# Attention phase: PE warm-up matmuls around the probability transposes, and earlier or later weight-slot conversion on ScalarE and VectorE around QKV and attention

A Trainium2 kernel in raw Bass, reviewed for correctness before it was run.

## The reference

~~~python
import math
import jax, jax.numpy as jnp
from jax import lax
import numpy as np
D_MODEL = 1024
BATCH = 1
SEQ = 512
DEPTH = 2
N_MIXERS = 2
HEAD_DIM = 64
N_HEADS = D_MODEL // HEAD_DIM
N_KV_HEADS = N_HEADS // 4
GROUP = N_HEADS // N_KV_HEADS
Q_DIM = N_HEADS * HEAD_DIM
KV_DIM = N_KV_HEADS * HEAD_DIM
QKV_DIM = Q_DIM + 2 * KV_DIM
WINDOW = 128
BLOCK = 128
ROT_DIM = HEAD_DIM // 4
ROPE_THETA = 500000.0
CONV_CH = D_MODEL
CONV_WIDTH = 31
D_FF = 2816
FFN_RES_WEIGHT = 0.5
NORM_EPS = 1e-6
LN_EPS = 1e-5
N_ATTN_LAYERS = (DEPTH + 1) // 2
N_CONV_LAYERS = DEPTH // 2
kernel_name = "hybrid_swa_sink_conformer_conv_macaron"
def rms_norm(x, g):
    xf = x.astype(jnp.float32)
    y = xf * lax.rsqrt(jnp.mean(xf * xf, axis=-1, keepdims=True) + NORM_EPS)
    return (y * g.astype(jnp.float32)).astype(x.dtype)
def layer_norm(x, g, b):
    xf = x.astype(jnp.float32)
    mu = jnp.mean(xf, axis=-1, keepdims=True)
    xc = xf - mu
    var = jnp.mean(xc * xc, axis=-1, keepdims=True)
    y = xc * lax.rsqrt(var + LN_EPS) * g.astype(jnp.float32) + b.astype(jnp.float32)
    return y.astype(x.dtype)
def swiglu(h, w_in, w_out):
    gu = h @ w_in
    gate, up = gu[..., :D_FF], gu[..., D_FF:]
    return (jax.nn.silu(gate) * up) @ w_out
def rope_tables(seq_len):
    pos = jnp.arange(seq_len, dtype=jnp.float32)
    inv_freq = ROPE_THETA ** (-jnp.arange(0, ROT_DIM, 2, dtype=jnp.float32) / ROT_DIM)
    ang = pos[:, None] * inv_freq[None, :]
    return jnp.cos(ang), jnp.sin(ang)
def apply_partial_rope(x, cos, sin):
    half = ROT_DIM // 2
    shape = (1, x.shape[1]) + (1,) * (x.ndim - 3) + (half,)
    c, s = cos.reshape(shape), sin.reshape(shape)
    xr = x[..., :ROT_DIM].astype(jnp.float32)
    x1, x2 = xr[..., :half], xr[..., half:]
    rot = jnp.concatenate([x1 * c - x2 * s, x2 * c + x1 * s], axis=-1).astype(x.dtype)
    return jnp.concatenate([rot, x[..., ROT_DIM:]], axis=-1)
def sliding_window_sink_attention(h, w_qkv, b_qkv, w_o, b_o, sinks, cos, sin):
    B, S, _ = h.shape
    nb = S // BLOCK
    qkv = h @ w_qkv + b_qkv
    q = qkv[..., :Q_DIM].reshape(B, S, N_KV_HEADS, GROUP, HEAD_DIM)
    k = qkv[..., Q_DIM:Q_DIM + KV_DIM].reshape(B, S, N_KV_HEADS, HEAD_DIM)
    v = qkv[..., Q_DIM + KV_DIM:].reshape(B, S, N_KV_HEADS, HEAD_DIM)
    q = apply_partial_rope(q, cos, sin)
    k = apply_partial_rope(k, cos, sin)
    qb = q.reshape(B, nb, BLOCK, N_KV_HEADS, GROUP, HEAD_DIM)
    kb = k.reshape(B, nb, BLOCK, N_KV_HEADS, HEAD_DIM)
    vb = v.reshape(B, nb, BLOCK, N_KV_HEADS, HEAD_DIM)
    k_prev = jnp.concatenate([jnp.zeros_like(kb[:, :1]), kb[:, :-1]], axis=1)
    v_prev = jnp.concatenate([jnp.zeros_like(vb[:, :1]), vb[:, :-1]], axis=1)
    kw = jnp.concatenate([k_prev, kb], axis=2)
    vw = jnp.concatenate([v_prev, vb], axis=2)
    scale = 1.0 / math.sqrt(HEAD_DIM)
    scores = jnp.einsum('bnqhgd,bnkhd->bnhgqk', qb, kw,
                        preferred_element_type=jnp.float32) * scale
    q_pos = jnp.arange(BLOCK)[:, None] + BLOCK
    k_pos = jnp.arange(2 * BLOCK)[None, :]
    diff = q_pos - k_pos
    band = (diff >= 0) & (diff < WINDOW)
    first = (jnp.arange(nb) == 0)[:, None, None] & (k_pos < BLOCK)[None]
    valid = band[None] & ~first
    scores = jnp.where(valid[None, :, None, None], scores, -1e30)
    sink = jnp.broadcast_to(
        sinks.astype(jnp.float32).reshape(1, 1, N_KV_HEADS, GROUP, 1, 1),
        scores.shape[:-1] + (1,))
    probs = jax.nn.softmax(jnp.concatenate([scores, sink], axis=-1), axis=-1)[..., :-1]
    out = jnp.einsum('bnhgqk,bnkhd->bnqhgd', probs.astype(vw.dtype), vw)
    out = out.reshape(B, S, Q_DIM)
    return out @ w_o + b_o
def conformer_conv_module(h, w_pw1, b_pw1, w_dw, b_dw, ln_g, ln_b, w_pw2, b_pw2):
    a = h @ w_pw1 + b_pw1
    u = a[..., :CONV_CH] * jax.nn.sigmoid(a[..., CONV_CH:])
    y = lax.conv_general_dilated(
        u, w_dw[:, None, :].astype(u.dtype), window_strides=(1,),
        padding=[(CONV_WIDTH - 1, 0)],
        dimension_numbers=('NWC', 'WIO', 'NWC'),
        feature_group_count=CONV_CH) + b_dw
    y = jax.nn.silu(layer_norm(y, ln_g, ln_b))
    return y @ w_pw2 + b_pw2
def setup_inputs(seed: int = 0) -> dict:
    key = jax.random.key(seed)
    ks = jax.random.split(key, 20)
    def nrm(k, shape, scale):
        return jax.random.normal(k, shape, jnp.float32) * scale
    na, nc = N_ATTN_LAYERS, N_CONV_LAYERS
    return {
        "x": nrm(ks[0], (BATCH, SEQ, D_MODEL), 1.0),
        "norm_pre": 1.0 + nrm(ks[1], (DEPTH, 3, D_MODEL), 0.05),
        "norm_post": 1.0 + nrm(ks[2], (DEPTH, 3, D_MODEL), 0.05),
        "w_ffn_in": nrm(ks[3], (DEPTH, 2, D_MODEL, 2 * D_FF), D_MODEL ** -0.5),
        "w_ffn_out": nrm(ks[4], (DEPTH, 2, D_FF, D_MODEL), D_FF ** -0.5),
        "attn_w_qkv": nrm(ks[5], (na, D_MODEL, QKV_DIM), D_MODEL ** -0.5),
        "attn_b_qkv": nrm(ks[6], (na, QKV_DIM), 0.02),
        "attn_w_o": nrm(ks[7], (na, Q_DIM, D_MODEL), Q_DIM ** -0.5),
        "attn_b_o": nrm(ks[8], (na, D_MODEL), 0.02),
        "attn_sinks": nrm(ks[9], (na, N_HEADS), 0.5),
        "conv_w_pw1": nrm(ks[10], (nc, D_MODEL, 2 * CONV_CH), D_MODEL ** -0.5),
        "conv_b_pw1": nrm(ks[11], (nc, 2 * CONV_CH), 0.02),
        "conv_w_dw": nrm(ks[12], (nc, CONV_WIDTH, CONV_CH), CONV_WIDTH ** -0.5),
        "conv_b_dw": nrm(ks[13], (nc, CONV_CH), 0.02),
        "conv_ln_g": 1.0 + nrm(ks[14], (nc, CONV_CH), 0.05),
        "conv_ln_b": nrm(ks[15], (nc, CONV_CH), 0.02),
        "conv_w_pw2": nrm(ks[16], (nc, CONV_CH, D_MODEL), CONV_CH ** -0.5),
        "conv_b_pw2": nrm(ks[17], (nc, D_MODEL), 0.02),
    }
def reference(x, norm_pre, norm_post, w_ffn_in, w_ffn_out,
              attn_w_qkv, attn_b_qkv, attn_w_o, attn_b_o, attn_sinks,
              conv_w_pw1, conv_b_pw1, conv_w_dw, conv_b_dw, conv_ln_g, conv_ln_b,
              conv_w_pw2, conv_b_pw2):
    h = x
    cos, sin = rope_tables(x.shape[1])
    for i in range(DEPTH):
        f = swiglu(rms_norm(h, norm_pre[i, 0]), w_ffn_in[i, 0], w_ffn_out[i, 0])
        h = h + FFN_RES_WEIGHT * rms_norm(f, norm_post[i, 0])
        t = rms_norm(h, norm_pre[i, 1])
        j = i // N_MIXERS
        if i % N_MIXERS == 0:
            t = sliding_window_sink_attention(t, attn_w_qkv[j], attn_b_qkv[j], attn_w_o[j],
                                              attn_b_o[j], attn_sinks[j], cos, sin)
        else:
            t = conformer_conv_module(t, conv_w_pw1[j], conv_b_pw1[j], conv_w_dw[j],
                                      conv_b_dw[j], conv_ln_g[j], conv_ln_b[j],
                                      conv_w_pw2[j], conv_b_pw2[j])
        h = h + rms_norm(t, norm_post[i, 1])
        f = swiglu(rms_norm(h, norm_pre[i, 2]), w_ffn_in[i, 1], w_ffn_out[i, 1])
        h = h + FFN_RES_WEIGHT * rms_norm(f, norm_post[i, 2])
    return h
_drawn_inputs = setup_inputs
def setup_inputs(seed=0):
    import zlib
    import numpy as np
    out = dict(_drawn_inputs(seed))
    spreads = {}
    factors = {'attn_sinks': 3.917, 'conv_b_pw1': 4.851, 'conv_ln_b': 5.182, 'conv_b_pw2': 3.273}
    for name, (base, spread) in spreads.items():
        noise = np.random.default_rng([zlib.crc32(name.encode()), seed]).standard_normal(out[name].shape)
        drawn = base * np.exp(spread * noise) if base else spread * noise
        out[name] = __import__('jax').numpy.asarray(drawn.astype(out[name].dtype))
    for name, factor in factors.items():
        out[name] = (out[name] * factor).astype(out[name].dtype)
    return out
~~~

## The kernel before

This version passed the check below.

Parts that the change does not touch are left out, as marked.

~~~python
from contextlib import ExitStack
import numpy as np
import concourse.bass as bass
from concourse import mybir
F32 = mybir.dt.float32
F32R = mybir.dt.float32r
BF16 = mybir.dt.bfloat16
ALU = mybir.AluOpType
ACT = mybir.ActivationFunctionType
AX = mybir.AxisListType
P = 128
D = 1024
T = 512
KD = D // P
FF = 2816
KF = FF // P
FFN_GROUPS = (8, 8, 6)
HEADS, KV, HD = 16, 4, 64
GROUP = HEADS // KV
ROT, THETA = HD // 4, 500000.0
NB = T // P
CW = 31
RING = 4
BLK = 8
SLOT = BLK * P
EPS, LN_EPS = 1e-6, 1e-5
PH = 4
NT = T // PH
GC = P // PH
GROUPS = P // GC
SHIFTS = (CW - 2 + PH) // PH + 1
PAD = SHIFTS - 1
TAPS = SHIFTS * PH
EARLY = 4
SUBS = 6
HALF_WEIGHT = (0, 2, 3, 5)
FFN_SLOTS = 2 * KF + KD * len(FFN_GROUPS)
QKV_SLOTS, DOWN_SLOTS, PW1_SLOTS = 12, KD, 2 * KD
FFN0 = 0
QKV = FFN0 + FFN_SLOTS
WO = QKV + QKV_SLOTS
FFN1 = WO + DOWN_SLOTS
FFN2 = FFN1 + FFN_SLOTS
PW1 = FFN2 + FFN_SLOTS
PW2 = PW1 + PW1_SLOTS
FFN3 = PW2 + DOWN_SLOTS
SLOTS = FFN3 + FFN_SLOTS
# ... lines 48 to 53 left out
N_COLS = _at
# ... lines 55 to 57 left out
def build_program(nc, stream, xT, cols_in, rope_c, rope_s, perm_in, ident_in, ident_b_in, mask_in, taps_in, conv_in,
                  u_dram, z_dram, outT):
    ctx = ExitStack()
    with ctx:
        def sb(name, shape, dt=F32):
            return ctx.enter_context(nc.sbuf_tensor(name, shape, dt))
        def sem(name):
            return ctx.enter_context(nc.semaphore(name))
# ... lines 66 to 71 left out
        G, U = sb("gate_tmp", [P, 2, T]), sb("up_tmp", [P, 2, T])
# ... lines 73 to 83 left out
        V = sb("V", [P, NB + 1, KV * HD])
# ... lines 85 to 111 left out
        bank = [ctx.enter_context(nc.psum_tensor(f"bank{i}", [P, T], F32)) for i in range(8)]
        STAT, BCAST = bank[4], bank[5]
# ... lines 114 to 130 left out
        s_dve = sem("vector_chain")
        s_qb, s_perm, s_rope = sem("qk_biased"), sem("qk_permuted"), sem("qk_rotated")
        s_v = sem("v_ready")
        s_qk, s_m, s_exp, s_p = sem("scores_ready"), sem("max_ready"), sem("exp_done"), sem("probs_ready")
        s_t, s_ta, s_tb = sem("probs_transposed"), sem("probT_prev"), sem("probT_own")
        s_pv, s_ohi, s_o = sem("pv_done"), sem("o_hi_ready"), sem("o_ready")
# ... lines 137 to 243 left out
        CONSTS = 7 * 16
        @block.tensor
        def _(pe):
# ... lines 247 to 250 left out
            def x_block(s, k, last=KD - 1):
                return mm3(bank[s][:, :], (blk(w_hi, s, k), blk(w_lo, s, k)), (x_hi[:, k, :], x_lo[:, k, :]),
                           k == 0, k == last)
            def keep_warm(count):
                for _ in range(count):
                    nc.tensor.matmul(bank[7][:, :], ident_b[:, :], mask[:, 0, :], start=True, stop=True)
# ... lines 257 to 325 left out
            def post_stat(sub):
# ... lines 327 to 330 left out
                add_columns(ss, True, False)
                keep_warm(5)
                pe.wait_ge(s_fsq, KD * (sub + 1))
                add_columns(sq[:, 1, :], False, True).then_inc(s_stat, 1)
                keep_warm(5)
                pe.wait_ge(s_diag, 2 * sub + 2)
                pe.wait_ge(s_rpre, sub + 1)
                broadcast().then_inc(s_bc, 1)
                if sub < SUBS - 1:
                    keep_warm(10)
            def ffn(n0, index, sub):
                n, q = n0, KF * index
                for g, chunks in enumerate(FFN_GROUPS):
                    if g == 0:
                        first_body(n, sub)
                        bodies(n + RING, 2 * chunks - RING)
                    else:
                        bodies(n, 2 * chunks)
                    n += 2 * chunks
                    down(n, chunks, lambda k, q=q: (s_a, q + k + 1))
                    n += KD
                    q += chunks
                post_stat(sub)
            def qkv(n0, sub):
                first_body(n0, sub)
                pe.wait_ge(s_const, CONSTS)
                def permute(c):
                    pe.wait_ge(s_qb, c + 1)
                    if c >= 2:
                        pe.wait_ge(s_rope, c - 1)
                    src = kT[:, c, P:P + T] if c < 2 else qT[:, c - 2, :]
                    nc.tensor.matmul(bank[6 + c % 2][:, :], perm[:, :], src, start=True, stop=True
                                     ).then_inc(s_perm, 1)
                after = {4: (0, 1), 5: (2, 3), 6: (4, 5), 7: (6,), 8: (7,), 9: (8,)}
                for c in range(RING, 10):
                    body(n0 + c, c % RING)
                    for j in after[c]:
                        permute(j)
                for half in range(2):
                    n, s = n0 + 10 + half, 2 + half
                    pe.wait_ge(s_lo, n + 1)
                    for t in (2, 3, 0, 1):
                        if half == 0:
                            pe.wait_ge(s_evac, n0 + {2: 7, 3: 8, 0: 9, 1: 10}[t])
                        for kk in range(4):
                            k = 4 * half + kk
                            w = blk(w_hi, s, kk, 2 * P), blk(w_lo, s, kk, 2 * P)
                            tok = slice(t * P, (t + 1) * P)
                            last = mm3(bank[t][:, 0:2 * P], (x_hi[:, k, tok], x_lo[:, k, tok]), w,
                                       k == 0, k == KD - 1)
                    last.then_inc(s_mm, 1)
                    if half == 0:
                        permute(9)
                        scores(0)
            def scores(t):
                n, cp = divmod(t, 4)
                if t < 4:
                    pe.wait_ge(s_rope, 2 + 2 * (cp + 1))
                if t == 0:
                    pe.wait_ge(s_zeros, 2)
                    pe.wait_ge(s_rpre, 2)
                if t == 1:
                    pe.wait_ge(s_evac, QKV + QKV_SLOTS)
                if t >= 2:
                    pe.wait_ge(s_exp, t - 1)
                for b in range(2):
                    out = bank[(4, 0)[t % 2] + b]
                    nc.tensor.matmul(out[:, :], ident_b[:, :], mask[:, min(n, 1), :], start=True, stop=False)
                    for cc in range(2):
                        c, half = 2 * cp + cc, slice(b * HD, (b + 1) * HD)
                        last = nc.tensor.matmul(out[:, cc * 2 * P:(cc + 1) * 2 * P],
                                                qT[half, c, n * P:(n + 1) * P],
                                                kT[half, c // GROUP, n * P:(n + 2) * P],
                                                start=False, stop=(cc == 1))
                last.then_inc(s_qk, 1)
            def attention():
                def transposes(t):
                    pe.wait_ge(s_p, t + 1)
                    if t == 0:
                        pe.wait_ge(s_rope, 10)
                    if t:
                        pe.wait_ge(s_ta, t)
                        pe.wait_ge(s_tb, t)
                    for kb in range(2):
                        for j in range(4):
                            last = nc.tensor.transpose(bank[6 + kb][:, j * P:(j + 1) * P],
                                                       prob[t % 2][:, j, kb * P:(kb + 1) * P], ident[:, :])
                    last.then_inc(s_t, 1)
                def values(t):
                    n, cp = divmod(t, 4)
                    kc = cp // 2
                    pe.wait_ge(s_ta, t + 1)
                    pe.wait_ge(s_tb, t + 1)
                    if t == 0:
                        pe.wait_ge(s_v, 2)
                    if t >= 2:
                        pe.wait_ge(s_o, t - 1)
                    for b in range(2):
                        for kb in range(2):
                            kv = 2 * kc + b
                            last = nc.tensor.matmul(bank[2 + t % 2][b * HD:(b + 1) * HD, 0:2 * P],
                                                    V[:, n + kb, kv * HD:(kv + 1) * HD],
                                                    probT[t % 2][:, kb, b * 2 * P:(b + 1) * 2 * P],
                                                    start=(kb == 0), stop=(kb == 1))
                    last.then_inc(s_pv, 1)
                def out_product(k0, k1):
                    for k in range(k0, k1):
                        if k == 0:
                            pe.wait_ge(s_exp, steps)
                        if k % 2 == 0:
                            pe.wait_ge(s_o, steps - 4 + k // 2 + 1)
                        for s in range(2):
                            if k == 0:
                                pe.wait_ge(s_lo, WO + s + 1)
                            last = mm3(bank[s][:, :], (blk(w_hi, s, k), blk(w_lo, s, k)),
                                       (a_hi[:, k, :], a_lo[:, k, :]), k == 0, k == KD - 1)
                            if k == KD - 1:
                                last.then_inc(s_mm, 1)
                def whole_product(n, s):
                    pe.wait_ge(s_lo, n + 1)
                    pe.wait_ge(s_evac, n + (1 - RING))
                    for k in range(KD):
                        last = mm3(bank[s][:, :], (blk(w_hi, s, k), blk(w_lo, s, k)),
                                   (a_hi[:, k, :], a_lo[:, k, :]), k == 0, k == KD - 1)
                    last.then_inc(s_mm, 1)
                steps = 4 * NB
                transposes(0)
                scores(1)
                scores(2)
                for t in range(1, steps):
                    if t + 2 < steps:
                        scores(t + 2)
                    values(t - 1)
                    transposes(t)
                    if t == steps - 2:
                        out_product(0, 2)
                    if t == steps - 1:
                        out_product(2, 4)
                values(steps - 1)
                out_product(4, KD)
                for s in (2, 3):
                    whole_product(WO + s, s)
                with pe.Fori(1, KD // RING) as i:
                    for s in range(RING):
                        whole_product(RING * i + (WO + s), s)
            def convolution(n0, sub):
                def convolve(j):
                    pe.wait_ge(s_ug[j % 2], 16 * (j // 2 + 1))
                    if j == 0:
                        pe.wait_ge(s_zeros, 4)
                    if j >= 2:
                        pe.wait_ge(s_zg, j - 1)
                    for g in range(GROUPS):
                        pe.wait_ge(s_mat, GROUPS * j + g + 1)
                        for m in range(SHIFTS):
                            last = nc.tensor.matmul(bank[6 + j % 2][:, g * NT:(g + 1) * NT],
                                                    mats[g][:, m, :, :].rearrange("p c q -> p (c q)"),
                                                    ug[:, j % 2, g, m:m + NT], start=(m == 0), stop=(m == PAD))
                        last.then_inc(s_cv, 1)
                def sum_groups(out, src, first, last):
                    for g in range(GROUPS):
                        ins = nc.tensor.matmul(out[:, 0:NT], same_q, src[:, g, :], start=(first and g == 0),
                                               stop=(last and g == GROUPS - 1))
                    return ins
                def sum_early():
                    pe.wait_ge(s_rpre, sub + 1)
                    for j in range(EARLY):
                        pe.wait_ge(s_zg, j + 1)
                        last = sum_groups(BCAST, zg[j], j == 0, j == EARLY - 1)
                    last.then_inc(s_m0mm, 1)
                def sum_rest(j):
                    pe.wait_ge(s_zc, j + 1)
                    sum_groups(BCAST, zg[j % 4], j == EARLY, j == KD - 1).then_inc(s_dlmm, 1)
                def sum_squares(j):
                    if j == 0:
                        pe.wait_ge(s_root, 2 * sub + 1)
                    pe.wait_ge(s_zsq, j + 1)
                    sum_groups(STAT, zsq[j % 3], j == 0, j == KD - 1).then_inc(s_sqmm, 1)
                first_body(n0, sub)
                for j in range(2, KD - 2):
                    body(n0 + 2 * j, 2 * j % RING)
                    body(n0 + 2 * j + 1, (2 * j + 1) % RING)
                    convolve(j - 2)
                body(n0 + 12, 0)
                sum_early()
                body(n0 + 13, 1)
                convolve(4)
                body(n0 + 14, 2)
                convolve(5)
                for j in range(3):
# ... lines 521 to 532 left out
            def layer_norm():
                keep_warm(3)
                pe.wait_ge(s_dldiag, 1)
                nc.tensor.matmul(bank[6][:, :], ones[:, :], dl_diag, start=True, stop=True).then_inc(s_lbc, 1)
# ... lines 537 to 560 left out
        def _(act):
            def next_slot(n, s, turn):
                act.wait_ge(s_raw[s], 16 * turn + 32)
                act.wait_ge(s_mm, n + 1)
# ... lines 565 to 571 left out
                if stat_count > 1:
                    act.wait_ge(s_diag, stat_count - 1)
                nc.scalar.activation(root_col[:, :], STAT[:, 0:NB], ACT.Sqrt, bias=eps[:, 0:1], scale=1.0 / D
                                     ).then_inc(s_root, 1)
            def keep_r_pre(sub):
                act.wait_ge(s_bc, 2 * sub + 1)
                nc.scalar.activation(r_pre[:, :], BCAST[:, :], ACT.Copy).then_inc(s_rpre, 1)
            def sqrt_table():
                nc.scalar.activation(tiny[:, 0:1], eps[:, 0:1], ACT.Sqrt)
            def pair_steps(n, s, turn, q, chunk, first=False):
                if not first:
                    next_slot(n, s, turn)
                act.wait_ge(s_evac, n + 1)
                g = G[:, (s // 2) % 2, :]
                nc.scalar.activation(g, g, ACT.Silu).then_inc(s_act, 1)
                act.wait_ge(s_prod, q + 1)
                nc.scalar.activation(a_hi[:, chunk, :], U[:, (s // 2) % 2, :], ACT.Copy).then_inc(s_ahi, 1)
                next_slot(n + 1, s + 1, turn)
            def down(n0, last_of=None):
                if last_of is None:
                    with act.Fori(0, KD // RING) as i:
                        for s in range(RING):
                            next_slot(RING * i + (n0 + s), s, i + n0 // RING)
                    return
                sqrt_table()
                for m in range(KD):
                    n, s = n0 + m, m % RING
                    if n + RING < SLOTS and m < KD - 1:
                        next_slot(n, s, n // RING)
                    act.wait_ge(s_evac, n + 1)
                    if m >= 3:
                        act.wait_ge(s_facc, (KD - 2) * last_of + m - 2)
                    nc.scalar.activation(ss[:, :] if m == 0 else sq[:, m % 2, :], f[:, m, :], ACT.Square
                                         ).then_inc(s_fsq, 1)
            def boundary(sub, n0):
                root_of(2 * sub + 2)
                if sub == SUBS - 1:
                    return
                next_slot(n0 - 1, RING - 1, n0 // RING - 1)
                for k in range(KD):
                    act.wait_ge(s_h, KD * sub + k + 1)
                    x_chunk(sub + 1, k)
                root_of(2 * sub + 3)
                next_slot(n0, 0, n0 // RING)
                keep_r_pre(sub + 1)
            def ffn(n0, index, sub):
                n, q = n0, KF * index
                for g, chunks in enumerate(FFN_GROUPS):
                    if g == 0:
                        for p in range(2):
                            pair_steps(n + 2 * p, 2 * p, n // RING, q + p, p, first=(p == 0))
                    with act.Fori(1 if g == 0 else 0, 2 * chunks // RING) as i:
                        for p in range(2):
                            pair_steps(RING * i + (n + 2 * p), 2 * p, i + n // RING, 2 * i + (q + p),
                                       bass.ds(2 * i + p, 1))
                    n += 2 * chunks
                    down(n, sub if g == len(FFN_GROUPS) - 1 else None)
                    n += KD
                    q += chunks
                boundary(sub, n0 + FFN_SLOTS)
            def qkv(n0):
                for c in range(QKV_SLOTS):
                    n, s = n0 + c, c % RING
                    if 1 <= c <= 10:
                        act.wait_ge(s_evac, n)
                        dst = kT[:, c - 1, P:P + T] if c <= 2 else qT[:, c - 3, :]
                        nc.scalar.activation(dst, G[:, (c - 1) % 2, :], ACT.Identity, bias=col("b_qk", c - 1)
                                             ).then_inc(s_qb, 1)
                    if c == QKV_SLOTS - 1:
                        exps(0)
                    if c:
                        next_slot(n, s, n // RING)
            def exps(t):
                act.wait_ge(s_m, t + 1)
                if t >= 2:
                    act.wait_ge(s_t, t - 1)
                for b in range(2):
                    for cc in range(2):
                        j = 2 * b + cc
                        nc.scalar.activation(prob[t % 2][:, j, :],
                                             bank[(4, 0)[t % 2] + b][:, cc * 2 * P:(cc + 1) * 2 * P], ACT.Exp,
                                             bias=neg_m[:, t % 2, j:j + 1], scale=HD ** -0.5,
                                             accum_out=row_sum[:, t % 2, j:j + 1])
                nc.scalar.activation(sink_e[:, t % 2, :], sink_in[:, t % 2, :], ACT.Exp).then_inc(s_exp, 1)
            def attention():
                def copy_prev(t):
                    act.wait_ge(s_t, t + 1)
                    if t >= 2:
                        act.wait_ge(s_pv, t - 1)
                    nc.scalar.activation(probT[t % 2][:, 0, :], bank[6][:, :], ACT.Copy).then_inc(s_ta, 1)
                def out_hi(t):
                    n, cp = divmod(t, 4)
                    act.wait_ge(s_pv, t + 1)
                    nc.scalar.activation(a_hi[:, 2 * cp:2 * cp + 2, n * P:(n + 1) * P],
                                         bank[2 + t % 2][:, 0:2 * P].rearrange("p (c q) -> p c q", c=2), ACT.Copy
                                         ).then_inc(s_ohi, 1)
                steps = 4 * NB
                for t in range(steps):
                    if t + 1 < steps:
                        exps(t + 1)
                    if t:
                        out_hi(t - 1)
                    copy_prev(t)
                out_hi(steps - 1)
            def conv(n0):
                def square(j):
                    act.wait_ge(s_zc, j + 1)
                    if j >= 3:
                        act.wait_ge(s_sqmm, j - 2)
                    nc.scalar.activation(zsq[j % 3], zg[j % 4], ACT.Square).then_inc(s_zsq, 1)
                for j in range(KD):
                    for e in range(2):
                        n = n0 + 2 * j + e
                        if n > n0:
                            next_slot(n, n % RING, n // RING)
                        if (j, e) == (KD - 1, 0):
                            act.wait_ge(s_u, KD - 1)
                            for i in range(3):
                                square(i)
                    act.wait_ge(s_evac, n + 1)
                    g = G[:, j % 2, :]
                    nc.scalar.activation(g, g, ACT.Sigmoid, bias=col("b_pw1", KD + j)).then_inc(s_sig, 1)
                sqrt_table()
                for j in range(3, KD):
                    square(j)
                act.wait_ge(s_var, 1)
                nc.scalar.activation(std[:, :], var[:, :], ACT.Sqrt, bias=eps[:, 1:2]).then_inc(s_lroot, 1)
                nc.scalar.activation(tiny[:, 1:2], eps[:, 0:1], ACT.Silu)
                for m in range(KD):
                    act.wait_ge(s_z, m + 1)
                    nc.scalar.activation(f[:, m, :].rearrange("p (n q) -> p q n", q=PH),
                                         y[:, m, :].rearrange("p (q n) -> p q n", q=PH), ACT.Silu,
                                         bias=col("ln_b", m), scale=col("ln_g", m)).then_inc(s_zact, 1)
                    act.wait_ge(s_zact, m + 1)
# ... lines 706 to 718 left out
            root_of(1)
            next_slot(0, 0, 0)
            keep_r_pre(0)
            ffn(FFN0, 0, 0)
            qkv(QKV)
            attention()
            down(WO, 1)
            boundary(1, FFN1)
            ffn(FFN1, 1, 2)
# ... lines 728 to 733 left out
        def _(dve):
            chain = [0]
            def link(ins):
                chain[0] += 1
                ins.then_inc(s_dve, 1)
                dve.wait_ge(s_dve, chain[0])
            def next_slot(n, s):
                dve.wait_ge(s_hi, n + RING + 1)
                nc.vector.tensor_tensor(w_lo[:, s, :], raw[:, s, :], w_hi[:, s, :].bitcast(F32), ALU.subtract
# ... lines 743 to 767 left out
            def pair_steps(n, s, q, chunk, rpre, first=False):
                p = (s // 2) % 2
                if not first:
                    next_slot(n, s)
                scale_to(G[:, p, :], s, n, rpre)
                scale_to(U[:, p, :], s + 1, n + 1)
# ... lines 774 to 777 left out
                nc.vector.tensor_tensor(a_lo[:, chunk, :], U[:, p, :], a_hi[:, chunk, :].bitcast(F32), ALU.subtract
                                        ).then_inc(s_a, 1)
                next_slot(n + 1, s + 1)
            def evacuate(n, s, m, how):
                dve.wait_ge(s_mm, n + 1)
# ... lines 783 to 794 left out
            def down(n0, how, last_of=None):
                if last_of is None:
                    with dve.Fori(0, KD // RING) as i:
                        for s in range(RING):
                            n = RING * i + (n0 + s)
                            next_slot(n, s)
                            evacuate(n, s, bass.ds(RING * i + s, 1), how)
                    return
                for m in range(KD):
# ... lines 804 to 807 left out
                    if n + RING < SLOTS and m < KD - 1:
                        next_slot(n, s)
            def boundary(sub, n0):
                invert(2 * sub + 2)
                if sub < SUBS - 1:
                    next_slot(n0 - 1, RING - 1)
                dve.wait_ge(s_bc, 2 * sub + 2)
                def normalise(k):
# ... lines 816 to 829 left out
                if not last:
                    x_lo_of(sub + 1, KD - 1)
                    invert(2 * sub + 3)
                    next_slot(n0, 0)
            def ffn(n0, index, sub):
                n, q = n0, KF * index
# ... lines 836 to 848 left out
            def qkv(n0):
                dve.wait_ge(s_const, CONSTS)
                def rotate(c):
# ... lines 852 to 854 left out
                    link(nc.vector.tensor_tensor(U[:, 1, :], x, rc[:, :], ALU.mult))
                    nc.vector.tensor_tensor(x, U[:, 0, :], U[:, 1, :], ALU.add).then_inc(s_rope, 1)
                    dve.wait_ge(s_rope, c + 1)
                after = {4: (0, 1), 5: (2, 3), 6: (4, 5), 7: (6,), 8: (7,), 9: (8,), 10: (9,)}
                for c in range(QKV_SLOTS):
                    n, s = n0 + c, c % RING
                    if c == QKV_SLOTS - 1:
                        maxima(0)
                        normalise(0)
                    elif c:
                        next_slot(n, s)
                    if c < 10:
                        if c >= 2:
                            dve.wait_ge(s_qb, c - 1)
                        scale_to(G[:, c % 2, :], s, n, 2)
                    for j in after.get(c, ()):
                        rotate(j)
                dve.wait_ge(s_mm, n0 + QKV_SLOTS)
                for t in range(NB):
                    nc.vector.scalar_tensor_tensor(out=V[:, t + 1, :], in0=bank[t][:, 0:2 * P],
                                                   scalar=r_col[:, t:t + 1],
                                                   in1=cols[:, COLS["b_v"]:COLS["b_v"] + 2 * P],
                                                   op0=ALU.mult, op1=ALU.add).then_inc(s_evac if t < 2 else s_v, 1)
            def maxima(t):
                n, cp = divmod(t, 4)
                i = t % 2
                sinks = cols[:, COLS["sinks"] + 4 * cp:COLS["sinks"] + 4 * cp + 4]
                dve.wait_ge(s_qk, t + 1)
                if t >= 2:
                    dve.wait_ge(s_exp, t - 1)
                for b in range(2):
                    ins = nc.vector.reduce_max(mx[:, i, 2 * b:2 * b + 2],
                                               bank[(4, 0)[i] + b][:, :].rearrange("p (c k) -> p c k", c=2),
                                               axis=AX.X)
                link(ins)
                link(nc.vector.scalar_tensor_tensor(out=m_row[:, :], in0=mx[:, i, :], scalar=HD ** -0.5,
                                                    in1=sinks, op0=ALU.mult, op1=ALU.max))
                nc.vector.tensor_scalar(neg_m[:, i, :], m_row[:, :], -1.0, None, ALU.mult)
                nc.vector.tensor_tensor(sink_in[:, i, :], sinks, m_row[:, :], ALU.subtract).then_inc(s_m, 1)
            def normalise(t):
                i = t % 2
                dve.wait_ge(s_exp, t + 1)
                link(nc.vector.tensor_tensor(den[:, :], row_sum[:, i, :], sink_e[:, i, :], ALU.add))
                link(nc.vector.reciprocal(den[:, :], den[:, :]))
                for j in range(4):
                    ins = nc.vector.tensor_scalar(prob[i][:, j, :], prob[i][:, j, :], den[:, j:j + 1], None,
                                                  ALU.mult)
                ins.then_inc(s_p, 1)
            def attention():
                def copy_own(t):
                    dve.wait_ge(s_t, t + 1)
                    if t >= 2:
                        dve.wait_ge(s_pv, t - 1)
                    nc.vector.tensor_copy(probT[t % 2][:, 1, :], bank[7][:, :]).then_inc(s_tb, 1)
                def out_lo(t):
                    n, cp = divmod(t, 4)
                    at = slice(2 * cp, 2 * cp + 2), slice(n * P, (n + 1) * P)
                    dve.wait_ge(s_ohi, t + 1)
                    nc.vector.tensor_tensor(a_lo[:, at[0], at[1]],
                                            bank[2 + t % 2][:, 0:2 * P].rearrange("p (c q) -> p c q", c=2),
                                            a_hi[:, at[0], at[1]].bitcast(F32), ALU.subtract).then_inc(s_o, 1)
                steps = 4 * NB
                maxima(1)
                next_slot(WO - 1, (WO - 1) % RING)
                for t in range(steps):
                    if t:
                        normalise(t)
                    if t + 2 < steps:
                        maxima(t + 2)
                    if t:
                        out_lo(t - 1)
                    copy_own(t)
                out_lo(steps - 1)
            def conv(n0):
                def gate(j):
                    if j >= 2:
                        dve.wait_ge(s_ud[j % 2], 16 * (j // 2))
                    dve.wait_ge(s_sig, j + 1)
                    nc.vector.scalar_tensor_tensor(out=u[j % 2].rearrange("p (q n) -> p n q", q=PH),
                                                   in0=U[:, j % 2, :].rearrange("p (n q) -> p n q", q=PH),
                                                   scalar=col("b_pw1", j),
                                                   in1=G[:, j % 2, :].rearrange("p (n q) -> p n q", q=PH),
                                                   op0=ALU.add, op1=ALU.mult).then_inc(s_u, 1)
                def matrices(j):
                    shape = [P, SHIFTS, GC, PH]
                    dve.wait_ge(s_taps[j % 2], 16 * (j // 2 + 1))
                    for g in range(GROUPS):
                        if j:
                            dve.wait_ge(s_cv, GROUPS * (j - 1) + g + 1)
                        nc.vector.tensor_tensor(mats[g], same_c[:, None, :, None].broadcast_to(shape),
                                                taps[:, j % 2, g, :, None, :].broadcast_to(shape), ALU.mult
                                                ).then_inc(s_mat, 1)
                def biased(j):
                    dve.wait_ge(s_cv, GROUPS * (j + 1))
                    if j >= 4:
                        dve.wait_ge(s_zd[j % 4], 16)
                        dve.wait_ge(s_zsq, j - 3)
                    if j - 4 >= EARLY:
                        dve.wait_ge(s_dlmm, j - 4 - EARLY + 1)
                    nc.vector.tensor_tensor(zg[j % 4], bank[6 + j % 2][:, :].rearrange("p (g n) -> p g n", g=GROUPS),
                                            b_dw[:, GROUPS * j:GROUPS * (j + 1), None].broadcast_to([P, GROUPS, NT]),
                                            ALU.add).then_inc(s_zg, 1)
                def centre(j):
                    dve.wait_ge(s_zg, j + 1)
                    nc.vector.tensor_tensor(zg[j % 4], zg[j % 4], m0[:, None, :].broadcast_to([P, GROUPS, NT]),
                                            ALU.subtract).then_inc(s_zc, 1)
                def on_phases(out, v, done):
                    nc.vector.tensor_tensor(out.rearrange("p (q n) -> p q n", q=PH),
                                            ident[:, 0:PH, None].broadcast_to([P, PH, NT]),
                                            v[:, None, :].broadcast_to([P, PH, NT]), ALU.mult).then_inc(done, 1)
                for j in range(KD):
                    for e in range(2):
                        n = n0 + 2 * j + e
                        if n > n0:
                            next_slot(n, n % RING)
                        scale_to((U, G)[e][:, j % 2, :], n % RING, n, 5)
                        if (j, e) == (KD - 1, 0):
                            matrices(6)
                            biased(5)
                            centre(5)
                    gate(j)
                    if 1 <= j < KD - 2:
                        matrices(j - 1)
                    if 2 <= j < KD - 2:
                        biased(j - 2)
                    if j == KD - 2:
                        dve.wait_ge(s_m0mm, 1)
                        nc.vector.tensor_scalar(m0[:, :], BCAST[:, 0:NT], 1.0 / (EARLY * P), None, ALU.mult
                                                ).then_inc(s_m0, 1)
                        dve.wait_ge(s_m0, 1)
                        for i in range(EARLY):
                            centre(i)
                        matrices(5)
                        biased(4)
                        centre(4)
                matrices(7)
# ... lines 991 to 1037 left out
            invert(1)
            next_slot(0, 0)
            ffn(FFN0, 0, 0)
            qkv(QKV)
            attention()
            down(WO, "b_o", 1)
            boundary(1, FFN1)
            ffn(FFN1, 1, 2)
# ... lines 1046 to 1100 left out
def kernel(x, norm_pre, norm_post, w_ffn_in, w_ffn_out, attn_w_qkv, attn_b_qkv, attn_w_o, attn_b_o, attn_sinks,
# ... lines 1102 to 1134 left out
    args = [nc.dram_tensor(n, a.shape, mybir.dt.from_np(a.dtype), kind="ExternalInput").ap() for n, a in ins.items()]
    out = nc.dram_tensor("outT", (D, T), F32, kind="ExternalOutput").ap()
    scratch = [nc.dram_tensor(n, (KD, P, T), F32).ap() for n in ("u_scratch", "z_scratch")]
# ... lines 1138 to 1141 left out
~~~

## The change

The change aims to keep the PE clock warm and to shorten the critical path into and through attention. Dummy matmuls into bank 7 fill the time in which the PE waits for the first softmax steps and for step 14. On ScalarE the high halves of the first refilled QKV weight slots are converted before the bias activations, so the PE receives its next weights sooner. On VectorE the low half of slot WO + 3, made by `next_slot(WO - 1)`, is computed after step 0's probability copy, because nothing needs it until the end of attention.

~~~diff
--- before.py
+++ after.py
@@ -404,14 +404,14 @@
                                                 start=False, stop=(cc == 1))
                 last.then_inc(s_qk, 1)
             def attention():
                 def transposes(t):
-                    pe.wait_ge(s_p, t + 1)
-                    if t == 0:
-                        pe.wait_ge(s_rope, 10)
                     if t:
                         pe.wait_ge(s_ta, t)
                         pe.wait_ge(s_tb, t)
+                    if t in (1, steps - 2):
+                        keep_warm(5)
+                    pe.wait_ge(s_p, t + 1)
                     for kb in range(2):
                         for j in range(4):
                             last = nc.tensor.transpose(bank[6 + kb][:, j * P:(j + 1) * P],
                                                        prob[t % 2][:, j, kb * P:(kb + 1) * P], ident[:, :])
@@ -453,8 +453,10 @@
                         last = mm3(bank[s][:, :], (blk(w_hi, s, k), blk(w_lo, s, k)),
                                    (a_hi[:, k, :], a_lo[:, k, :]), k == 0, k == KD - 1)
                     last.then_inc(s_mm, 1)
                 steps = 4 * NB
+                pe.wait_ge(s_rope, 10)
+                keep_warm(6)
                 transposes(0)
                 scores(1)
                 scores(2)
                 for t in range(1, steps):
@@ -631,16 +633,18 @@
                 boundary(sub, n0 + FFN_SLOTS)
             def qkv(n0):
                 for c in range(QKV_SLOTS):
                     n, s = n0 + c, c % RING
+                    if 1 <= c < RING:
+                        next_slot(n, s, n // RING)
                     if 1 <= c <= 10:
                         act.wait_ge(s_evac, n)
                         dst = kT[:, c - 1, P:P + T] if c <= 2 else qT[:, c - 3, :]
                         nc.scalar.activation(dst, G[:, (c - 1) % 2, :], ACT.Identity, bias=col("b_qk", c - 1)
                                              ).then_inc(s_qb, 1)
                     if c == QKV_SLOTS - 1:
                         exps(0)
-                    if c:
+                    if c >= RING:
                         next_slot(n, s, n // RING)
             def exps(t):
                 act.wait_ge(s_m, t + 1)
                 if t >= 2:
@@ -914,17 +918,18 @@
                                             bank[2 + t % 2][:, 0:2 * P].rearrange("p (c q) -> p c q", c=2),
                                             a_hi[:, at[0], at[1]].bitcast(F32), ALU.subtract).then_inc(s_o, 1)
                 steps = 4 * NB
                 maxima(1)
-                next_slot(WO - 1, (WO - 1) % RING)
                 for t in range(steps):
                     if t:
                         normalise(t)
                     if t + 2 < steps:
                         maxima(t + 2)
                     if t:
                         out_lo(t - 1)
                     copy_own(t)
+                    if t == 0:
+                        next_slot(WO - 1, (WO - 1) % RING)
                 out_lo(steps - 1)
             def conv(n0):
                 def gate(j):
                     if j >= 2:
~~~

## The check

The check is the build for the chip, then a run in the instruction-level simulator with its race detector on. The run must end, and the outputs must be finite and agree with the reference within bounds. The ways it can end:

A. it passes
B. a data race: two accesses to the same memory (SBUF, PSUM or DRAM) that nothing orders, a PSUM bank conflict among them
C. a semaphore race: a wait that different increments can meet, or an increment or clear that is not ordered with a wait and can change what the wait sees
D. deadlock or hang: instructions wait on each other for ever, whether the build finds the cycle, the simulator stops, or the run times out
E. NaN or inf turns up in an output or on the way
F. wrong values: finite, but they differ from the reference by more than the check allows
G. a read of memory that was never written or still holds another tile's data, or an access out of bounds
H. the build refuses the kernel: no space, an operand or instruction that the hardware rules do not allow, or a check of the builder such as low-precision accumulation
I. the chip stops the program with an error

## The review, before the run

**Bank 7, the riskiest spot.** `keep_warm` writes all of `bank[7]` with `start=True, stop=True`. In this phase VectorE reads that bank in two places: `rotate(c)` for odd c, after `permute(c)` writes `bank[6 + c % 2]`, and `copy_own(t)`.
- Before step 0, `pe.wait_ge(s_rope, 10)` now stands ahead of `keep_warm(6)`. `s_rope` rises once per rotation, on the last instruction of `rotate`. The tenth increment therefore covers the read of bank 7 by `rotate(9)` and of bank 6 by `rotate(8)`.
- For t = 1 and t = 14, `keep_warm(5)` follows `pe.wait_ge(s_tb, t)`. That count is reached when `copy_own(t-1)` has finished reading bank 7. If the warm-up stood above that wait it would race; it stands below it.
- Of banks 6 and 7, ScalarE reads only bank 6 here (`copy_prev`). Scores use banks 4, 5, 0 and 1, and values use banks 2 and 3.

**Values left in bank 7.** The four transposes overwrite all 512 columns before `s_t` rises, so no dummy result reaches `copy_own`. The dummy group is closed, and PE writes land in issue order. `ident_b` and `mask` were already used by `scores(0)`.

**Reordered PE waits.** `s_p` is now waited for after `s_ta` and `s_tb`, but still before the transposes read `prob`. The `s_rope` wait cannot block. `rotate(9)` runs at VectorE c = 10 and needs `permute(9)`, which the PE issues before it enters `attention()`. `steps` is assigned before the first call of the closure.

**ScalarE in QKV.** n0 = 68. For c = 1, 2, 3, `next_slot(n0+c)` now precedes the wait on `s_evac` n0+c.
- It needs `s_mm` ≥ n0+c+1. Those are blocks 0 to 3, which `first_body` computes in banks 0 to 3 from weights already split; its body is not shown. `conv` already calls `next_slot(n0+1)` straight after the same boundary.
- VectorE c = 1 needs `s_hi` ≥ n0+6, which ScalarE now gives earlier.
- VectorE c = 2 waits for `s_qb` ≥ 1. ScalarE's c = 1 activation supplies it after `s_evac` n0+1, which VectorE c = 0 has raised. c = 3 follows in the same way.
- At c = 4 the old order returns, with `s_evac` n0+4 coming from VectorE c = 3. No cycle.
- The calls for n0+1 to n0+11, which convert slots n0+5 to n0+15, are each made exactly once and in order, so `s_hi` and `s_qb` keep their sequences. The c = 11 call stays after `exps(0)`.
- Overwriting `w_hi[s]` is still guarded by `act.wait_ge(s_mm, n + 1)`. The PE reached that count only after the slot's `s_lo`, so VectorE's read of `w_hi` is covered too.

**VectorE `next_slot(WO-1)`.** WO = 80, so this call makes `w_lo[3]` for slot 83 and raises `s_lo` to 84.
- Its first PE consumer is `whole_product(WO + 3, 3)`, after the attention steps.
- `out_product` needs only `s_lo` 81 and 82, already given by the calls for slots 76 and 77. Slot 82 comes from slot 78.
- `copy_own(0)` needs `s_t` 1, which depends on `s_p` 1 and not on `s_lo` 84, so the delay closes no cycle.
- The matching `s_hi` 84 is raised at the end of ScalarE's `qkv`, before its attention steps.
- The increments stay in order, since `down(WO, ...)` comes later.

**`maxima(1)` now directly before `maxima(2)`.** `m_row` has one buffer. The second write to it comes after a linked `reduce_max`, as before. The removed `next_slot` supplied no wait on `maxima(1)`'s last reads. `mx`, `neg_m` and `sink_in` alternate by parity, and `s_exp` ≥ 1 frees parity 0.

**Shapes, dtypes, space, numerics.** There are no new buffers or operands, and no arithmetic that reaches the output changes.

The least trusted place is the warm-up on bank 7 just before `transposes(0)`, because the full body of `rotate` is not shown. Its closing increment and the wait on it are visible.

Chances: A 94, B 2, C 1, D 1.5, E 0.2, F 0.5, G 0.3, H 0.3, I 0.2.

Forecast: A

## The result

The version passed the check.

## An earlier try

An earlier version of this change failed with a data race:

~~~text
PsumBankConflict: PSUM bank conflict (core 0): PE WRITE(bank7) and the earlier DVE READ(bank7) both use PSUM bank 7, partitions 0-31, and nothing orders them: the earlier instruction is DVE instruction #300 and engine PE is only synchronized with DVE instructions through #295. Two engines may not access one 2048-byte PSUM bank within the same 32-partition quadrant at the same time, reads included and whether or not their bytes overlap (here partitions 0-127 on DVE and 0-127 on PE): the bank is one single-ported RAM per partition and the hardware does not arbitrate. On trn2 the NEFF runs to completion and NRT reports TRAINIUM_NC_ERROR_TYPE_PSUM_COLLISION (NRT_EXEC_COMPLETED_WITH_ERR, code 1004), a colliding read can return corrupted data and a colliding Activation or DVE write is mostly dropped; measured for every pairing of a PE write, an Activation read or write and a DVE read or write in one block, clean across quadrants and across banks. Order the two with a semaphore wait, or put them on different banks. (neuron-cc's scheduler fences such pairs, in a pass concourse does not run; Tile serializes the accesses to each PSUM bank.)
[cut]
~~~

From that version to this one:

~~~diff
--- before.py
+++ after.py
@@ -399,24 +399,24 @@
                     for cc in range(2):
                         c, half = 2 * cp + cc, slice(b * HD, (b + 1) * HD)
                         last = nc.tensor.matmul(out[:, cc * 2 * P:(cc + 1) * 2 * P],
                                                 qT[half, c, n * P:(n + 1) * P],
                                                 kT[half, c // GROUP, n * P:(n + 2) * P],
                                                 start=False, stop=(cc == 1))
                 last.then_inc(s_qk, 1)
             def attention():
                 def transposes(t):
-                    pe.wait_ge(s_p, t + 1)
-                    if t == 0:
-                        pe.wait_ge(s_rope, 10)
                     if t:
                         pe.wait_ge(s_ta, t)
                         pe.wait_ge(s_tb, t)
+                    if t in (1, steps - 2):
+                        keep_warm(5)
+                    pe.wait_ge(s_p, t + 1)
                     for kb in range(2):
                         for j in range(4):
                             last = nc.tensor.transpose(bank[6 + kb][:, j * P:(j + 1) * P],
                                                        prob[t % 2][:, j, kb * P:(kb + 1) * P], ident[:, :])
                     last.then_inc(s_t, 1)
                 def values(t):
                     n, cp = divmod(t, 4)
                     kc = cp // 2
                     pe.wait_ge(s_ta, t + 1)
@@ -448,18 +448,19 @@
                                 last.then_inc(s_mm, 1)
                 def whole_product(n, s):
                     pe.wait_ge(s_lo, n + 1)
                     pe.wait_ge(s_evac, n + (1 - RING))
                     for k in range(KD):
                         last = mm3(bank[s][:, :], (blk(w_hi, s, k), blk(w_lo, s, k)),
                                    (a_hi[:, k, :], a_lo[:, k, :]), k == 0, k == KD - 1)
                     last.then_inc(s_mm, 1)
                 steps = 4 * NB
+                pe.wait_ge(s_rope, 10)
                 keep_warm(6)
                 transposes(0)
                 scores(1)
                 scores(2)
                 for t in range(1, steps):
                     if t + 2 < steps:
                         scores(t + 2)
                     values(t - 1)
                     transposes(t)
@@ -912,27 +913,28 @@
                 def out_lo(t):
                     n, cp = divmod(t, 4)
                     at = slice(2 * cp, 2 * cp + 2), slice(n * P, (n + 1) * P)
                     dve.wait_ge(s_ohi, t + 1)
                     nc.vector.tensor_tensor(a_lo[:, at[0], at[1]],
                                             bank[2 + t % 2][:, 0:2 * P].rearrange("p (c q) -> p c q", c=2),
                                             a_hi[:, at[0], at[1]].bitcast(F32), ALU.subtract).then_inc(s_o, 1)
                 steps = 4 * NB
                 maxima(1)
-                next_slot(WO - 1, (WO - 1) % RING)
                 for t in range(steps):
                     if t:
                         normalise(t)
                     if t + 2 < steps:
                         maxima(t + 2)
                     if t:
                         out_lo(t - 1)
                     copy_own(t)
+                    if t == 0:
+                        next_slot(WO - 1, (WO - 1) % RING)
                 out_lo(steps - 1)
             def conv(n0):
                 def gate(j):
                     if j >= 2:
                         dve.wait_ge(s_ud[j % 2], 16 * (j // 2))
                     dve.wait_ge(s_sig, j + 1)
                     nc.vector.scalar_tensor_tensor(out=u[j % 2].rearrange("p (q n) -> p n q", q=PH),
                                                    in0=U[:, j % 2, :].rearrange("p (n q) -> p n q", q=PH),
                                                    scalar=col("b_pw1", j),
~~~

## Which parts matter

Each of these was run through the same check:

- the change without its part at lines 408 to 410 (from `pe.wait_ge(s_p, t + 1)`) of the kernel before: passed the check
- the change without its part at lines 414 to 414 (from `for kb in range(2):`) of the kernel before: failed with a data race ("RaceCondition: Single-core race (core 0) / READ(f_out) without proper synchronization with prior op WRITE(f_out) which is Activation instruction #189, but this READ is only synchronized with Activation instructions through #188. / Prior Instruction I-6701 : ACT Activation wait:S[max_ready]>=1 out=[dt.float32@f_out_set:[[4096, 128], [1, 256]], dt.float32@row_sum_set:[[8, 128], [1, 1]]] in=[dt.float32@bank4_set:[[512, 128], [1, 256]], dt.float32@neg_m_set:[[8, 128], [1, 1]], 0.125, 0] func=ActivationFunctionType.Exp ")
- the change without its part at lines 457 to 457 (from `transposes(0)`) of the kernel before: passed the check

## Why

**Bank 7 before step 0.** This is the riskiest place, and the earlier try decides it.
- There, `keep_warm(6)` stood before `transposes(0)`, while `pe.wait_ge(s_rope, 10)` was still inside `transposes`. It failed with `PE WRITE(bank7) and the earlier DVE READ(bank7)`.
- The only VectorE read of bank 7 still uncovered at that point is in `rotate(9)`. `permute(9)` had waited only for `s_rope` 8 (`c - 1`), which covers rotations 0 to 7. `rotate(8)` reads bank 6, and `copy_own(0)` comes later.
- The numbers fit. Through `s_qb` 10 and `s_evac` n0+10 the PE knows VectorE up to the scaling at c = 9. Taking that as #295, three instructions of `rotate(8)` and one `next_slot` at c = 10 put the first instruction of `rotate(9)` at #300. Part of `rotate` and the body of `scale_to` are left out, so this is a consistency check.
- The passing version puts `pe.wait_ge(s_rope, 10)` directly above `keep_warm(6)`. The tenth `s_rope` increment sits on the last instruction of `rotate(9)`.

**Why the moved wait matters only for the warm-up.** Without the part at line 457, neither the hoisted `s_rope` wait nor `keep_warm(6)` exists, and the run passed.
- `transposes(0)` still waits for `s_p` 1, which `normalise(0)` raises at c = 11. On VectorE that is after `rotate(9)` at c = 10.
- So `s_p` already ordered the transposes after the bank 7 read. The new writer stood before `s_p` and needed its own wait.

**The `s_p` wait.** Without the part at line 414, `keep_warm(5)` is gone too and the PE no longer waits for `s_p` at all, and the run failed on `f_out`.
- Activation #189 waits on `max_ready` ≥ 1 and exponentiates bank 4, so it is the first activation of `exps(0)`.
- By elimination the unordered reader is `transposes(0)`, because VectorE's `normalise(0)` waits for `s_exp`. The engine of the read is not in the printed text.
- `s_rope` 10 brings the PE only as far as ScalarE's `next_slot` at c = 10. VectorE needs that call's `s_hi` before it runs `rotate(9)`. This fits the "#188" in the message.
- In the passing version, `pe.wait_ge(s_p, t + 1)` stands directly above the transposes.

**Removing the old waits.** Without the part at lines 408 to 410, the old `s_p` and `s_rope` waits remain at the top of `transposes`. That run passed too, so the old waits are harmless. They would only delay `keep_warm(5)` until the probabilities are ready.

**Bank 7 at t = 1 and t = 14.** `keep_warm(5)` follows the wait for `s_tb` t, raised by `copy_own(t-1)`. The loop also calls `values(t - 1)` first, which already waits for `s_ta` and `s_tb` at t. The warm-up is therefore ordered twice.

**Values in bank 7.** The dummy product fills all 512 columns. Each step's transposes already followed earlier PE writes to the same bank (`permute(9)` before step 0, the previous step's transposes after that), so they had to replace old contents before this change. The outputs passed.

**Moved slot conversions.** The visible counts close.
- ScalarE's `next_slot` for c = 1 to 3 waits on the first four blocks' `s_mm`, which do not need the postponed bias activations.
- VectorE's `next_slot(WO - 1)` prepares slot 83, first used by `whole_product(WO + 3, 3)`, long after `transposes(0)`.

The full version shows that these work together. Removing either move alone was not run, and neither was `keep_warm(5)` placed above the `s_tb` wait. Nothing shown measures whether any part saves time.

## On a chip

The pass does not show that the dummy matmuls keep the PE at full clock. The Trainium skill, page "TensorE: Matmul & The Clock Gate", says the gate follows a free-running window of about 3.4 µs, so the gain depends on where that window falls. No chip run or timing is shown.

## The review in hindsight

The forecast was right. The deciding step was tying `pe.wait_ge(s_rope, 10)` to the read of bank 7 by `rotate(9)` and noting that it now stands above `keep_warm(6)`. The earlier try failed exactly where that order was missing. The review also named this spot as the least trusted.

One step is wrong. On t = 1 and 14 it says of the `s_tb` wait: "If the warm-up stood above that wait it would race". The loop calls `values(t - 1)` just before `transposes(t)`, and `values` waits for `s_tb` at (t - 1) + 1 = t. The PE has therefore passed that count already, and the wait inside `transposes` is a repeat.

The review also left out that `s_p` 1 already implies `s_rope` 10, because `normalise(0)` follows `rotate(9)` on VectorE. That is why the old `s_rope` wait was redundant for the transposes and became necessary only for a writer placed before `s_p`.

## What to carry to other kernels

When filler work is put into a waiting gap, list what it writes and ask which wait freed that memory before. A wait just below the filler no longer protects it: here nothing ordered the dummy matmuls ahead of the `s_rope` wait after a VectorE read of bank 7, and the check reported a bank conflict. An apparently redundant wait can become the only guard once a new access moves in front of the wait that implied it. When a wait is moved down rather than deleted, check that it still stands above every access it guards; the run without the `s_p` wait failed with a data race on `f_out`.
